# A change to a kernel

A Trainium2 kernel in raw Bass. Each change is traced through the code before it is run; then its result is given, and at the end why.

## The inputs

From the reference program:

~~~python
D_MODEL = 1024
BATCH = 1
SEQ = 1024
DEPTH = 1
DEC_BATCH = 1
DEC_SEQ = 32
PAST_LEN = 2048
CHUNK = 64
N_META = 16
Q_BLOCK = 128
EPS = 1e-6
NEG = -1e30
MLA_HEADS = 8
QK_NOPE = 64
QK_ROPE = 32
V_DIM = 64
Q_LORA = 256
KV_LORA = 128
ROPE_BASE = 10000.0
ATTN_SCALE = (QK_NOPE + QK_ROPE) ** -0.5
MLA_DIM = MLA_HEADS * V_DIM
MLA_COLS = Q_LORA + KV_LORA + QK_ROPE
RWKV_HEADS = 8
RWKV_HEAD = 64
RWKV_DIM = RWKV_HEADS * RWKV_HEAD
DECAY_LORA = 64
AAA_LORA = 64
GATE_LORA = 128
LNX_EPS = 64e-5
RWKV_COLS = 3 * RWKV_DIM + DECAY_LORA + AAA_LORA + GATE_LORA
IN_COLS = MLA_COLS + RWKV_COLS
MIX_DIM = MLA_DIM + RWKV_DIM
D_FF = -(-8 * D_MODEL // (3 * 256)) * 256
kernel_name = 'hymba_mla_rwkv7_streaming_step'
~~~

The reference program's inputs, by name, type and shape:

~~~text
x_prompt: float32 [1, 1024, 1024]
x_sample: float32 [1, 32, 1024]
cache_kv_latent: float32 [1, 2048, 128]
cache_k_rope: float32 [1, 2048, 32]
state_wkv: float32 [1, 8, 64, 64]
state_shift: float32 [1, 1792]
meta_tokens: float32 [16, 1024]
norm_mix_g: float32 [1024]
w_in: float32 [1024, 2208]
q_norm_g: float32 [256]
w_q_up: float32 [256, 768]
kv_norm_g: float32 [128]
w_kv_up: float32 [128, 1024]
qn_nope_g: float32 [64]
qn_rope_g: float32 [32]
kn_nope_g: float32 [64]
kn_rope_g: float32 [32]
attn_out_g: float32 [512]
mu_shift: float32 [1792]
w0: float32 [512]
w2: float32 [64, 512]
a0: float32 [512]
a2: float32 [64, 512]
g2: float32 [128, 512]
k_k: float32 [512]
k_a: float32 [512]
r_k: float32 [8, 64]
lnx_g: float32 [512]
lnx_b: float32 [512]
w_out: float32 [1024, 1024]
norm_ffn_g: float32 [1024]
w_gate: float32 [1024, 2816]
w_up: float32 [1024, 2816]
w_down: float32 [2816, 1024]
~~~

## The kernel

This version passes the check below. Parts that the changes do not touch are left out, as marked.

~~~python
import numpy as np
from contextlib import ExitStack
import concourse.bass as bass
from concourse import mybir
F32 = mybir.dt.float32
ALU = mybir.AluOpType
ACT = mybir.ActivationFunctionType
AX = mybir.AxisListType
P = 128
D = 1024
KD = D // P
SEQ, META, SAMPLE, PAST = 1024, 16, 32, 2048
# ... lines 13 to 15 left out
H = 8
NOPE, ROPE, VD = 64, 32, 64
QKD = NOPE + ROPE
# ... lines 19 to 36 left out
ATTN_SCALE = float(QKD) ** -0.5
# ... lines 38 to 47 left out
CON = {}
_at = 0
for _n, _w in (("ident", P), ("one", 1), ("cum_inc", P), ("cum_exc", P), ("chunk", 2), ("b_mask", 2 * CHUNK),
# ... lines 51 to 55 left out
def constants():
# ... lines 57 to 62 left out
    put("ident", np.eye(P))
# ... lines 64 to 68 left out
    pair = (i % 2 == 0) & (t == i + 1)
# ... lines 70 to 79 left out
    half = ROPE // 2
    inv = np.float32(10000.0) ** (-np.arange(half, dtype=np.float32) / np.float32(half))
    pos = np.zeros((TILES, P), np.float32)
    pos[0, :META] = np.arange(META)
    pos[0, SAMPLE_ROW:SAMPLE_ROW + SAMPLE] = PAST + np.arange(SAMPLE)
    pos[1:] = (META + np.arange(SEQ)).reshape(TILES - 1, P)
    ang = pos.T[:, :, None] * inv[None, None, :]
# ... lines 87 to 89 left out
def bcast(ap, axis, n):
    shape = list(ap.shape)
    shape.insert(axis, n)
    return ap.unsqueeze(axis).broadcast_to(shape)
def layer_inputs(nc, g, io, phase):
    sb, sem = phase.sb, g.sem
# ... lines 96 to 103 left out
    wq = sb("wq", [P, QL // P, H * QKD])
    wkv = sb("wkv", [P, H * (NOPE + VD)])
    k_new = sb("k_new", [QKD, H, SAMPLE])
    q_new = sb("q_new", [QKD, H, SAMPLE])
# ... lines 108 to 134 left out
    qts = area[0:QKD, 1536:2560].rearrange("p (h n) -> p h n", h=H)
    kts = area[0:QKD, 2816:3840].rearrange("p (h n) -> p h n", h=H)
# ... lines 137 to 176 left out
        at = [sum(widths[:i]) for i in range(len(widths) + 1)]
# ... lines 178 to 192 left out
    def score(a, b):
        return sc[:, a:b, :] if a < CT else sc_new.unsqueeze(1)
# ... lines 195 to 197 left out
    def c_(name, rows=slice(0, P)):
        a, w = CON[name]
        return con[rows, a:a + w]
    v_rows = io.v.rearrange("t p h d -> (t p) h d")
    ident = c_("ident")
    heads = lambda ap: ap.rearrange("p (h n) -> p h n", h=H)
    eye8 = bcast(c_("eye"), 1, H)
    half = ROPE // 2
    n_lv = len(LEVELS)
    names = """x_in0 x_in1 con_in s_loaded x_squared xs_ok x_scaled ssq_ps mean_ok rstd_ok ip_ps p_ok sh_in
        lat_ssq st3_ms st3_ok lat_ok kr_ok latT_ps latT_ok xl_ok xk_ok xr_ok xv_ok lw_ok sg_e sg_ok loraT_ps loraT_ok lora_ps
        z_ok az_ok z_e a_e sig_ok a_ok up_ps sqk_ok sqq_ok v_ok kr96_ok gate_ok st24_ms st24_ok k96_ok q96_ok kT_ps qT_ps kts_ok qts_ok
# ... lines 210 to 212 left out
        row_in table_ok st_lat st_kv st_rw st_end init_ok w_sl0 w_sl1 w_sl2 dve_run act_run pool_run dve_once act_once pool_once
        cache_in cnew_in wT_ps wT_ok qn_ps qa_ok qr_ok krT_ps krT_ok kn_ps sq_ok red_ok ms_ok r_ok s_ps
        s1_ok sc_ok ct_ps ct_ok new_ok fill mx_ok end_ps top_ok diag_ok sub_ok e_ok inv_ok pcn_ok pct_ok
# ... lines 216 to 233 left out
    def turned(f):
# ... lines 235 to 241 left out
    def _(sp):
# ... lines 243 to 260 left out
        def last_row(f):
# ... lines 262 to 267 left out
            sp.dma_start(mixed[b][0:1, :], proj[1 - b][r - 1:r, MLA:]).then_inc(s["row_in"], 16)
# ... lines 269 to 290 left out
        def step(t):
# ... lines 292 to 298 left out
            if f < TILES:
# ... lines 300 to 318 left out
                else:
# ... lines 320 to 323 left out
                    sp.dma_start(io.qT[:, :, (f - 1) * P:f * P], qts).then_inc(s["st_kv"], 16)
# ... lines 325 to 338 left out
    def _(pe):
# ... lines 340 to 379 left out
        def transposes_lat(f):
# ... lines 381 to 385 left out
            for j in range(3):
                last = pe.transpose(pb[4][:, j * P:(j + 1) * P], lat[:, j * P:(j + 1) * P], ident)
            last.then_inc(s["latT_ps"], 1)
        def transposes_rw(t):
            pe.wait_ge(s["rw_ok"], t + 1)
            pe.wait_ge(s["GKm_ok"], min(t + 2, TILES))
            for j in range(4):
                last = pe.transpose(pb[5 if t < LAST else 3][:, j * P:(j + 1) * P], yb[:, j * P:(j + 1) * P], ident)
            last.then_inc(s["rwT_ps"], 1)
        def transposes_lora(f):
# ... lines 396 to 401 left out
            pe.transpose(turned(f)[:, 0:P], lw, ident)
            pe.transpose(turned(f)[:, P:2 * P], sg, ident).then_inc(s["loraT_ps"], 1)
# ... lines 404 to 426 left out
        def transposes_k(f):
# ... lines 428 to 432 left out
            for h in range(H):
                last = pe.transpose(pb[4 + h // 4][0:QKD, h % 4 * P:(h % 4 + 1) * P], k96[:, h, :], ident)
            last.then_inc(s["kT_ps"], 1)
        def transposes_q(f):
# ... lines 437 to 439 left out
            for h in range(H):
                last = pe.transpose(pb[6 + h // 4][0:QKD, h % 4 * P:(h % 4 + 1) * P], q96[:, h, :], ident)
# ... lines 442 to 455 left out
        def transposes_x(f):
# ... lines 457 to 462 left out
            for kind, (buf, ok) in enumerate(((aA[f % 2], "A_ok"), (rR, "R_ok"), (aB[f % 2], "B_ok"), (kK[f % 2], "K_ok"))):
                pe.wait_ge(s[ok], f + 1)
                for j in range(4):
                    last = pe.transpose(pb[4 + j][:, kind * P:(kind + 1) * P], buf[:, j * P:(j + 1) * P], ident)
# ... lines 467 to 491 left out
        def blocks(bank, left, right):
            for h in range(H):
                for c in range(2):
                    q = chunk(c)
                    last = mm(bank[q, h * 64:(h + 1) * 64], left[q, h, :], right[q, h, :])
# ... lines 497 to 586 left out
        def sample_setup(t, i):
            if t != LAST - 1:
                return
            if i < 2:
# ... lines 591 to 594 left out
                for x in range(4):
                    h = 4 * i + x
                    last = pe.transpose(pb[0][:, x * P:(x + 1) * P], wkv[:, h * P:(h + 1) * P], ident)
                last.then_inc(s["wT_ps"], 1)
            elif i == 2:
                pe.wait_ge(s["wT_ok"], 2)
                pe.wait_ge(s["cache_in"], 96)
                for x in range(CT // 4):
                    last = pe.transpose(pb[0][:, x * P:(x + 1) * P], krc[:, 4 * x:4 * x + 4, :].rearrange("p a d -> p (a d)"), ident)
# ... lines 604 to 613 left out
        def sample_keys(t, k):
# ... lines 615 to 623 left out
            else:
                pe.wait_ge(s["sq_ok"], k - 1)
# ... lines 626 to 633 left out
            if k % 4 == 3:
# ... lines 635 to 639 left out
                for x in range(4):
                    last = pe.transpose(bank_c[:, x * P:(x + 1) * P], cT[:, 4 * i + x, :], ident)
                last.then_inc(s["ct_ps"], 1)
        def sample_top():
            pe.wait_ge(s["ct_ok"], CT // 4)
            pe.wait_ge(s["mx_ok"], CT + 1)
            for f in range(2):
                last = pe.transpose(bank_c[:, f * P:(f + 1) * P], mx[:, f * P:(f + 1) * P], ident)
            last.then_inc(s["end_ps"], 1)
            pe.wait_ge(s["diag_ok"], 2)
# ... lines 650 to 652 left out
        def sample_mix():
            pe.wait_ge(s["sq_ok"], CT)
# ... lines 655 to 661 left out
        def sample_heads():
            pe.wait_ge(s["pcn_ok"], 2)
            for f in range(2):
                last = pe.transpose(bank_c[:, f * P:(f + 1) * P], pcs[:, f, :], ident)
# ... lines 666 to 672 left out
            for j in range(4):
                last = pe.transpose(banks_b[1][:, j * SAMPLE:(j + 1) * SAMPLE], at_s[:, j * P:(j + 1) * P], ident[0:SAMPLE, 0:SAMPLE])
# ... lines 675 to 778 left out
    def _(act):
        run = Run(act, "act_run")
        copy = lambda out, in_, **k: act.activation(out, in_, ACT.Copy, **k)
        four = lambda bank: bank.rearrange("p (h n) -> p h n", h=4)
        def piece(p, n):
# ... lines 784 to 786 left out
            if n == 0:
# ... lines 788 to 790 left out
                if p >= 2:
                    act.wait_ge(s["sh_in"], shifted(p - 2))
                    act.wait_ge(s["row_in"], 16 * (p - 1))
# ... lines 794 to 828 left out
        def lora_out(f):
# ... lines 830 to 832 left out
            copy(loraT[f % 2][:, :], turned(f)[:, 0:2 * P]).then_inc(s["loraT_ok"], 1)
# ... lines 834 to 864 left out
        def keys_out(f):
# ... lines 866 to 868 left out
            run(copy(kts[:, 0:4, :], four(pb[4][0:QKD, :])))
            copy(kts[:, 4:8, :], four(pb[5][0:QKD, :])).then_inc(s["kts_ok"], 1)
        def queries_out(f):
# ... lines 872 to 877 left out
            run(copy(qts[:, 0:4, :], four(pb[6][0:QKD, :]), scale=g_q[0:QKD, 0:1]))
            last = copy(qts[:, 4:8, :], four(pb[7][0:QKD, :]), scale=g_q[0:QKD, 0:1])
# ... lines 880 to 935 left out
        def sample_squares(t, k):
# ... lines 937 to 941 left out
            act.activation(sqs[k % 2], banks_a[k % 2][:, :], ACT.Square).then_inc(s["sq_ok"], 1)
# ... lines 943 to 1031 left out
    def _(pool):
# ... lines 1033 to 1068 left out
        def mixes_r(f):
# ... lines 1070 to 1072 left out
            if f:
                pool.wait_ge(s["row_in"], 16 * f)
# ... lines 1075 to 1096 left out
        def products(f):
# ... lines 1098 to 1100 left out
            pool.wait_ge(s["a_ok"], f + 1)
# ... lines 1102 to 1126 left out
        def sample_norms(t, first, n):
            if t != LAST:
                return
            for k in range(first, first + n):
                pool.wait_ge(s["ms_ok"], k + 1)
                tt(r8[:, k, :], r8[:, k, :], c_("minus_half")[:, 0:8], ALU.pow).then_inc(s["r_ok"], 1)
# ... lines 1133 to 1135 left out
        pool.memset(g_q[NOPE:QKD, :], 1.0).then_inc(s["pool_once"], 1)
# ... lines 1137 to 1183 left out
    def _(dve):
# ... lines 1185 to 1187 left out
        four = lambda bank: bank.rearrange("p (h n) -> p h n", h=4)
# ... lines 1189 to 1220 left out
        def rope_key(f):
# ... lines 1222 to 1230 left out
            run(tt(kr[:, 0:half], krn[:, 1, 0:half], krn[:, 2, half:], ALU.add))
            named(tt(kr[:, half:], krn[:, 1, half:], krn[:, 2, 0:half], ALU.add), "kr_ok", f + 1)
# ... lines 1233 to 1237 left out
        def mix_lora(f):
# ... lines 1239 to 1241 left out
            if f:
                dve.wait_ge(s["row_in"], 16 * f)
# ... lines 1244 to 1263 left out
        def rates(f):
# ... lines 1265 to 1274 left out
            named(ts(av[:, :], av[:, :], 0.5, 0.5, ALU.mult, ALU.add), "a_ok", f + 1)
# ... lines 1276 to 1303 left out
        def queries(f):
# ... lines 1305 to 1313 left out
            run(tt(rot[:, :, 0:half], rope2[:, 0, :, 0:half], rope2[:, 1, :, half:], ALU.add))
            named(tt(rot[:, :, half:], rope2[:, 0, :, half:], rope2[:, 1, :, 0:half], ALU.add), "q96_ok", f + 1)
# ... lines 1316 to 1416 left out
        def sample_scores(t, k):
            if t != LAST:
                return
            if k < CT:
                if k == 0:
                    dve.wait_ge(s["st_kv"], kv_stored(TILES))
                dve.wait_ge(s["sq_ok"], k + 1)
                named(red(r8[:, k, :], heads(sqs[k % 2])), "red_ok", k + 1)
                ts(r8[:, k, :], r8[:, k, :], 1.0 / NOPE, EPS, ALU.mult, ALU.add).then_inc(s["ms_ok"], 1)
            if k:
                k, B = k - 1, banks_b[(k - 1) % 2]
                dve.wait_ge(s["s_ps"], k + 1)
                dve.wait_ge(s["r_ok"], k + 1)
# ... lines 1430 to 1432 left out
        def sample_top():
            dve.wait_ge(s["end_ps"], TOP)
            named(dve.tensor_reduce(top, bank_c[:, 0:2 * P].rearrange("p (f n) -> p f n", f=2), AX.X, ALU.max), "top_ok", 1)
            for f in range(2):
                ts(diag[:, f, :], ident, top[:, f:f + 1], None, ALU.mult).then_inc(s["diag_ok"], 1)
# ... lines 1438 to 1478 left out
        decayed_bk(0)
        bonus_sum(0)
        x_sum(2)
        x_out(0)
        row_mean(2)
        masks_b(0)
        masks_k(0)
        for t in range(TILES):
            f = t + 1
            level_t(t, 0)
            sample_scores(t, 0)
            lat_means(f)
            if t:
                y_out(t - 1)
            lats(f)
            level_d(t, 0)
            sample_scores(t, 1)
            rope_key(f)
            level_t(t, 1)
            sample_scores(t, 2)
            mix_lora(f)
            level_d(t, 1)
            sample_scores(t, 3)
            mix_key(f)
            level_t(t, 2)
            sample_scores(t, 4)
            lora_add(f)
            level_d(t, 2)
            sample_scores(t, 5)
            key_norm(f)
            rates(f)
            level_t(t, 3)
            sample_scores(t, 6)
            qk_sums(f)
            level_d(t, 3)
            sample_scores(t, 7)
            key_mods(f)
            level_t(t, 4)
            sample_scores(t, 8)
            keys(f)
            queries(f)
            sample_setup(t)
            sample_scores(t, 9)
            absorbed(t)
            sample_scores(t, 10)
            state_in(t, 0)
            sample_scores(t, 11)
            state_out(t, 0)
            x_sum(t + 3)
            decayed_a(f)
            sample_scores(t, 12)
            state_in(t, 1)
            decayed_bk(f)
            row_mean(t + 3)
            sample_scores(t, 13)
            state_out(t, 1)
            bonus_sum(f)
            x_out(f)
            sample_scores(t, 14)
            y_mean(t)
            sample_scores(t, 15)
            sample_scores(t, 16)
            y_var(t)
            masks_b(f)
            masks_k(f)
        sample_top()
        sample_weights()
        y_out(LAST)
        sample_heads()
def prompt_attention(nc, g, io, phase):
    sb, sem, pb, con = phase.sb, g.sem, g.pb, g.con
    QT_N, PAIRS = SEQ // P, H // 2
    qT = [sb(f"qT{i}", [P, SEQ]) for i in range(4)]
    kT = [sb(f"kT{i}", [P, KEYS]) for i in range(4)]
    vh = [sb(f"vh{i}", [P, TILES, VD]) for i in range(4)]
    first = [max(0, P * k - CHUNK) for k in range(TILES)]
    size = [min(P, KEYS - P * k) for k in range(TILES)]
    at = [sum(SEQ - q for q in first[:k]) for k in range(TILES + 1)]
    pT = [sb(f"pT{i}", [P, at[-1]]) for i in range(2)]
    tot = [sb(f"tot{i}", [P, SEQ]) for i in range(2)]
# ... lines 1559 to 1564 stand in the diff
    norm = sb("norm", [P, QT_N])
    diag = sb("diag", [P, QT_N, P])
    ones = sb("ones", [P, P])
    g_attn = sb("g_attn", [P, 4])
    ident = con[:, CON["ident"][0]:CON["ident"][0] + P]
    one = con[:, CON["one"][0]:CON["one"][0] + 1]
    minus_half = con[:, CON["minus_half"][0]:CON["minus_half"][0] + QT_N]
    units_b = []
    for k in range(TILES):
        w = SEQ - first[k]
        n = -(-w // 512)
        units_b += [(k, first[k] + w * j // n, first[k] + w * (j + 1) // n) for j in range(n)]
    through = [max(u for u, (kt, _, _) in enumerate(units_b) if kt <= k) + 1 for k in range(TILES)]
    units_a = []
    for t in range(QT_N):
        w = META + (t + 1) * P
# ... lines 1581 to 1610 stand in the diff
            b = head % 4
            sp.dma_start(qT[b][0:QKD, :], io.qT[:, head, :]).then_inc(s[f"qk_in{b}"], 16)
            sp.dma_start(kT[b][0:QKD, :], io.kT[:, head, :]).then_inc(s[f"qk_in{b}"], 16)
        def load_v(head):
# ... lines 1615 to 1620 stand in the diff
            load_v(head)
        for head in range(2, 4):
            load_qk(head)
            load_v(head)
        sp.dma_start(g_attn[:, :], io.g_attn).then_inc(s["rw_in"], 16)
        sp.dma_start(g.mixT[:, 4:, 0:SEQ], io.rwT[:, :, P:]).then_inc(s["rw_in"], 16)
# ... lines 1627 to 1639 stand in the diff
        def maxima(head):
            b = head % 4
            pe.wait_ge(s[f"qk_in{b}"], head // 4 * 32 + 32)
            for u, (t, _, x, y, _) in enumerate(units_a):
                pos = pos_a(head, u)
                if head >= 2:
                    pe.wait_ge(*before(pos, head // 2 - 1))
                elif pos - 2 * NB >= RING:
# ... lines 1648 to 1665 stand in the diff
                pe.matmul(bank(pos)[0:size[k], 0:y - x], kT[b][:, k * P:k * P + size[k]], qT[b][:, x:y], start=True, stop=True
                          ).then_inc(s["b_ps"], 1)
        def mix(pair, half):
            out, q0 = pb[6 + half], half * HALF
            if half == 0:
                pe.wait_ge(s["b_ok"], (pair + 1) * 2 * NB)
                for head in (2 * pair, 2 * pair + 1):
                    pe.wait_ge(s[f"v_in{head % 4}"], head // 4 * 32 + 32)
            if pair:
                pe.wait_ge(s["rec_ok"], 2 * pair - 1 + half)
            for k in range(TILES):
                q = max(q0, first[k])
                if q >= q0 + HALF:
                    break
                x = at[k] + q - first[k]
                for a in range(2):
                    last = pe.matmul(out[64 * a:64 * a + 64, q - q0:], vh[(2 * pair + a) % 4][0:size[k], k, :],
                                     pT[a][0:size[k], x:x + q0 + HALF - q], start=k == 0, stop=True, skip_group_check=k > 0)
            last.then_inc(s["pv_ps"], 1)
        def sums(pair):
            pe.wait_ge(s["ones_ok"], 1)
            pe.wait_ge(s["tot_ok"], 2 * pair + 2)
            for half in range(2):
                pe.wait_ge(s["raw_ok"], 2 * pair + half + 1)
                for a in range(2):
                    last = pe.matmul(pb[6 + half][64 * a:64 * a + 64, :], ones[:, 0:64], tot[a][:, half * HALF:half * HALF + HALF],
                                     start=True, stop=True)
# ... lines 1693 to 1714 stand in the diff
        pe.wait_ge(s["wo_in"], 32)
        pe.wait_ge(s["rw_in"], 48)
        for u, n in ((0, 0), (0, 1), (0, 2), (1, 0), (1, 1)):
            from_rwkv(u, n)
        pe.wait_ge(s["acc_ok"], PAIRS)
        for t in range(QT_N):
            last = pe.matmul(pb[7][:, t:t + 1], acc[:, t * P:(t + 1) * P], one, start=True, stop=True)
        last.then_inc(s["ss_ps"], 1)
        from_rwkv(1, 2)
        for t in range(QT_N):
            pe.wait_ge(s["diag_ok"], t + 1)
            last = pe.matmul(pb[6 + t // 4][:, t % 4 * P:(t % 4 + 1) * P], ones[:, :], diag[:, t, :], start=True, stop=True)
            if t % 4 == 3:
# ... lines 1728 to 1738 stand in the diff
                act.wait_ge(s["b_ps"], head * NB + u + 1)
                o, src = at[k] - first[k], bank(pos_b(head, u))
                parts = [(x, y, size[k])]
                if x == first[k]:
                    steps = [80] if k == 0 else [16, 80] if k < QT_N else [16]
                    parts = [(x + CHUNK * i, x + CHUNK * i + CHUNK, n) for i, n in enumerate(steps)]
                    if parts[-1][1] < y:
                        parts.append((parts[-1][1], y, size[k]))
                for q, e, n in parts:
                    last = act.activation(p[0:n, o + q:o + e], src[0:n, q - x:e - x], ACT.Exp, scale=ATTN_SCALE)
                last.then_inc(s["b_ok"], 1)
        def raw(pair):
# ... lines 1751 to 1756 stand in the diff
                act.wait_ge(s["acc_ok"], j)
# ... lines 1758 to 1774 stand in the diff
            act.activation(diag[:, t, :], ident, ACT.Copy, scale=norm[:, t:t + 1]).then_inc(s["diag_ok"], 1)
    @block.gpsimd
    def _(pool):
        fixed = 0
        def fix(ap, value):
            nonlocal fixed
            fixed += 1
            pool.memset(ap, value).then_inc(s["fixed"], 1)
            pool.wait_ge(s["fixed"], fixed)
        n_tot = 0
        def step(ins):
            nonlocal n_tot
            n_tot += 1
            ins.then_inc(s["new_ok"], 1)
            pool.wait_ge(s["new_ok"], n_tot)
        def totals(head):
            p, out, pair = pT[head % 2], tot[head % 2], head // 2
            pool.wait_ge(s["b_ok"], head * NB + through[1])
            if pair:
                pool.wait_ge(s["sum_ps"], 2 * pair)
            step(pool.tensor_copy(out[:, 0:CHUNK], p[:, 0:CHUNK]))
            step(pool.tensor_tensor(out[:, CHUNK:], p[:, CHUNK:SEQ], p[:, at[1]:at[2]], ALU.add))
            for k in range(2, QT_N):
                pool.wait_ge(s["b_ok"], head * NB + through[k])
                step(pool.tensor_tensor(out[:, first[k]:], out[:, first[k]:], p[:, at[k]:at[k + 1]], ALU.add))
            pool.wait_ge(s["b_ok"], head * NB + NB)
            k = TILES - 1
            pool.tensor_tensor(out[0:META, first[k]:], out[0:META, first[k]:], p[0:META, at[k]:], ALU.add).then_inc(s["tot_ok"], 1)
            pool.wait_ge(s["tot_ok"], head + 1)
        def add_squares(j):
            pool.wait_ge(s["sq_ok"], j + 1)
            if j:
                pool.tensor_tensor(acc[:, :], acc[:, :], sq[:, :], ALU.add).then_inc(s["acc_ok"], 1)
                pool.wait_ge(s["acc_ok"], j + 1)
            else:
                pool.sem_inc(s["acc_ok"], 1)
        for b in range(4):
            fix(qT[b][QKD:P, :], 0.0)
            fix(kT[b][QKD:P, :], 0.0)
            fix(kT[b][QKD:QKD + 1, :], 1.0)
        for k in range(QT_N):
            for p in pT:
                pool.memset(p[:, at[k]:at[k] + P], 0.0).then_inc(s["fixed"], 1)
        pool.memset(ones[:, :], 1.0).then_inc(s["ones_ok"], 1)
        step(pool.tensor_copy(g.mixT[:, 0:4, SEQ:], g.mix_s[:, :, :]))
        for pair in range(PAIRS):
            totals(2 * pair)
            totals(2 * pair + 1)
            if pair:
                add_squares(pair - 1)
        add_squares(PAIRS - 1)
        pool.wait_ge(s["ms_ok"], 1)
        pool.tensor_tensor(norm[:, :], norm[:, :], minus_half, ALU.pow).then_inc(s["pow_ok"], 1)
    @block.vector
    def _(dve):
        def maxima(head):
            for u, (t, slot, x, y, end) in enumerate(units_a):
                dve.wait_ge(s["a_ps"], head * NA + u + 1)
                w, src = y - x - (CHUNK if end else 0), bank(pos_a(head, u))
                last = dve.tensor_reduce(part[:, t, slot:slot + 1], src[:, 0:w], AX.X, ALU.max)
                if end:
                    last = dve.tensor_reduce(part[CHUNK:P, t, 3:4], src[CHUNK:P, w:y - x], AX.X, ALU.max)
# ... lines 1837 to 1843 stand in the diff
            dve.tensor_scalar(own, own, -1.0, None, ALU.mult).then_inc(s["neg_ok"], 1)
        def outputs(pair, half):
            n, c = 2 * pair + half + 1, slice(half * HALF, half * HALF + HALF)
            dve.wait_ge(s["sum_ps"], n)
            dve.reciprocal(rec[:, c], pb[6 + half][:, :]).then_inc(s["rec_ok"], 1)
            dve.wait_ge(s["rec_ok"], n)
            dve.tensor_tensor(g.mixT[:, pair, c], g.mixT[:, pair, c], rec[:, c], ALU.mult).then_inc(s["o_ok"], 1)
        dve.memset(part[:, :, :], -3.0e38).then_inc(s["part_ok"], 1)
        dve.wait_ge(s["part_ok"], 1)
        maxima(0)
        maxima(1)
        for pair in range(PAIRS):
            if pair < PAIRS - 1:
                maxima(2 * pair + 2)
                maxima(2 * pair + 3)
            for half in range(2):
                outputs(pair, half)
        dve.wait_ge(s["ss_ps"], 1)
        dve.tensor_scalar(norm[:, :], pb[7][:, 0:QT_N], 1.0 / MLA_OUT, EPS, ALU.mult, ALU.add).then_inc(s["ms_ok"], 1)
        dve.wait_ge(s["rw_in"], 48)
        for half in range(2):
            dve.wait_ge(s["bc_ps"], half + 1)
            c = slice(half * HALF, half * HALF + HALF)
            for j in range(4):
                dve.scalar_tensor_tensor(g.mixT[:, j, c], g.mixT[:, j, c], g_attn[:, j:j + 1], pb[6 + half][:, :], ALU.mult, ALU.mult
                                         ).then_inc(s["mix_ok"], 1)
def tail(nc, g, io, phase):
    sb, sem, pb, con = phase.sb, g.sem, g.pb, g.con
    HT = TOK // 2
    NW = HT // 2
    FH, KH = FB // 2, KD // 2
    TT_ = -(-TOK // P)
    width = [min(P, TOK - P * t) for t in range(TT_)]
    ident = con[:, CON["ident"][0]:CON["ident"][0] + P]
    minus_half = con[:, CON["minus_half"][0]:CON["minus_half"][0] + TT_]
    row_ms = sb("row_ms", [P, TT_])
    g_ffn = sb("g_ffn", [P, KD])
    hid_ = sb("hid", [P, FB * TOK])
    hid = hid_[:, :].rearrange("p (k n) -> p k n", k=FB)
    hT = hid[:, 12:20, :]
    acc, hsq = hid[:, 20, :], hid[:, 21, :]
    rb = sb("rb", [P, TOK])
    g11 = sb("g11", [P, NW])
    diag = hid_[:, 9 * TOK:9 * TOK + TT_ * P].rearrange("p (t n) -> p t n", t=TT_)
    ones = hid_[:, 6 * TOK:6 * TOK + P]
    wo = [w[:, :, :] for w in g.wo] + [hid_[:, (7 + i) * TOK:(7 + i) * TOK + KD * P].rearrange("p (k n) -> p k n", k=KD) for i in range(2)]
    u_sum = [sb(f"u_sum{i}", [P, KH * HT]) for i in range(3)]
    wA = [sb(f"wA{i}", [P, 2 * KD * P + 3 * KH * P]) for i in range(2)]
    p1_ = [sb(f"p1_{i}", [P, NW]) for i in range(2)]
    part = [sb(f"part{i}", [P, NW]) for i in range(3)]
    yout = sb("yout", [P, 4, NW])
    th = [yout[:, i, :] for i in range(4)]
    uT = g.mixT
    T1u, T2u, T4u = (x[:, :].rearrange("p (k n) -> p k n", k=KH) for x in u_sum)
    B11u, B12u, B21u, B22u = (uT[:, KH * a:KH * a + KH, HT * c:HT * c + HT] for a in range(2) for c in range(2))
    ab = [w[:, 0:2 * KD * P].rearrange("p (a k n) -> p a k n", a=2, k=KD) for w in wA]
    sw = [w[:, 2 * KD * P:].rearrange("p (s k n) -> p s k n", s=3, k=KH) for w in wA]
    mix_ = uT[:, :, :].rearrange("p k n -> p (k n)")
    T1d, T2d = (mix_[:, i * FH * NW:(i + 1) * FH * NW].rearrange("p (k n) -> p k n", k=FH) for i in range(2))
    sum_w = KH * HT
    T4d = [u_sum[0][:, 0:8 * NW].rearrange("p (k n) -> p k n", k=8), u_sum[1][:, 0:3 * NW].rearrange("p (k n) -> p k n", k=3)]
    S4d = mix_[:, 2 * FH * NW:2 * FH * NW + FH * P].rearrange("p (k n) -> p k n", k=FH)
    hres = mix_[:, 2 * FH * NW + FH * P:2 * FH * NW + FH * P + 4 * NW].rearrange("p (a n) -> p a n", a=4)
    S2d = u_sum[2][:, 0:FH * P].rearrange("p (k n) -> p k n", k=FH)
    S1d = u_sum[1][:, 3 * NW:3 * NW + 10 * P].rearrange("p (k n) -> p k n", k=10), u_sum[2][:, FH * P:12 * P].rearrange("p (k n) -> p k n", k=1)
    Alo, Ahi = (w[:, 0:FB * P].rearrange("p (k n) -> p k n", k=FB) for w in wA)
    names = """x_in0 x_in1 x_in2 g_in in0 in1 in2 in3 lo_read u_hi1 waited zero ps_done h_ok sq_ok acc_ok ssq_ps ms_ok r_ok diag_ok rb_ps rb_ok u_lo u_hi h_st
        t1_ok t2_ok t3_ok t4_ok w_in0 w_in1 s1_ok s2_ok s3_ok s4_ok p1_ps p6_ps p7_ps p5_ps x_ps z_ps w_ps
        p1_ok y_done u3_ok c22_ok x_done z_done w_done th11 th22 th21 th12 c_ok hid_ok
        a11_in a12_in a21_in a22_in e1_ok e2_ok e3_ok e4_ok f1_ok f2_ok f3_ok f4_ok q1_ps q6_ps q7_ps q5_ps q4_ps q2_ps q3_ps
        q1_ok q_u2 q_u3 q_c22 q_x q_z q_w res_in y_ok y_st c22_s c11_ok c21_ok c12_ok y_r""".split()
    s = {n: sem("t_" + n) for n in names}
    block = phase.block()
    UNITS = 2 * FH
    X_PARTS = ((0, 1), (1, 4), (4, KD))
    DOWN = [(nh, j) for nh in range(2) for j in range(KH)]
    @block.sync
    def _(sp):
        def load(u, b):
            sp.dma_start(wo[b], io.w_out[u]).then_inc(s[f"in{b}"], 16)
# ... lines 1924 to 1943 left out
        def rows(j):
            return io.w_down[j]
        for n, (nh, j) in enumerate(DOWN):
# ... lines 1947 to 1951 left out
            sp.dma_start(Alo[:, 0:FH], rows(j)[:, 0:FH]).then_inc(s["a11_in"], 16)
            if n == 0:
                sp.dma_start(Alo[:, FH:], rows(j)[:, FH:]).then_inc(s["a12_in"], 16)
# ... lines 1955 to 1957 left out
            sp.dma_start(Ahi[:, 0:FH], rows(j + KH)[:, 0:FH]).then_inc(s["a21_in"], 16)
# ... lines 1959 to 1961 left out
            sp.dma_start(Ahi[:, FH:], rows(j + KH)[:, FH:]).then_inc(s["a22_in"], 16)
            if n:
                sp.wait_ge(s["q2_ps"], n)
                sp.wait_ge(s["e4_ok"], n)
                sp.dma_start(Alo[:, FH:], rows(j)[:, FH:]).then_inc(s["a12_in"], 16)
# ... lines 1967 to 1987 left out
    def _(pe):
# ... lines 1989 to 2004 left out
        def row_sums():
            pe.wait_ge(s["acc_ok"], KD)
# ... lines 2007 to 2009 left out
        def row_factors():
            pe.wait_ge(s["diag_ok"], TT_)
# ... lines 2012 to 2014 left out
        def product(bank, left, right, depth, done, first=True):
            for k in range(depth):
                ins = pe.matmul(pb[bank][:, 0:NW], left(k), right(k), start=first and k == 0, stop=k == depth - 1,
# ... lines 2018 to 2020 left out
        for u in range(UNITS):
            b = u % 2
            pe.wait_ge(s[f"w_in{b}"], 32 * (u // 2 + 1))
            for nh in range(2):
                it, c = 2 * u + nh, slice(nh * NW, nh * NW + NW)
                X, Y, Z, W = (4 * (it % 2) + i for i in range(4))
                half = lambda t: (lambda k: t[:, k, c])
# ... lines 2028 to 2038 left out
                product(X, left(A11), half(B11u), KH, "p1_ps")
                if it == 0:
# ... lines 2041 to 2043 left out
                    product(W, left(sw[b][:, 0]), half(T1u), KH, "p5_ps")
# ... lines 2045 to 2049 left out
                product(Y, left(sw[b][:, 1]), half(T2u), KH, "p6_ps")
# ... lines 2051 to 2055 left out
                product(Z, left(S3), half(B12u), KH, "p7_ps")
# ... lines 2057 to 2059 left out
                else:
# ... lines 2061 to 2063 left out
                    product(W, left(sw[b][:, 0]), half(T1u), KH, "p5_ps")
                pe.wait_ge(s["p1_ok"], it + 1)
                product(X, left(A12), half(B21u), KH, "x_ps", first=False)
# ... lines 2067 to 2069 left out
                product(Z, left(A22), half(T4u), KH, "z_ps", first=False)
                pe.wait_ge(s["s4_ok"], u + 1)
                pe.wait_ge(s["c22_ok"], it + 1)
                product(W, left(sw[b][:, 2]), half(B22u), KH, "w_ps", first=False)
# ... lines 2074 to 2114 left out
    def _(act):
        def weighted(k, c, ok):
            act.wait_ge(s["h_ok"], 3 * k + 3)
            act.activation(uT[:, k, c], hT[:, k, c], ACT.Copy, scale=g_ffn[:, k:k + 1]).then_inc(s[ok], 1)
# ... lines 2119 to 2127 left out
        for u in range(UNITS):
            for nh in range(2):
# ... lines 2130 to 2132 left out
                act.activation(p1_[it % 2][:, :], pb[X][:, 0:NW], ACT.Copy).then_inc(s["p1_ok"], 1)
                if it == 0:
                    act.wait_ge(s["r_ok"], 1)
                    for t in range(TT_):
                        act.activation(diag[:, t, :], ident, ACT.Copy, scale=row_ms[:, t:t + 1]).then_inc(s["diag_ok"], 1)
# ... lines 2138 to 2148 left out
        for n in range(len(DOWN)):
# ... lines 2150 to 2152 left out
            act.activation(p1_[n % 2][:, :], pb[4 * (n % 2)][:, 0:NW], ACT.Copy).then_inc(s["q1_ok"], 1)
    @block.gpsimd
    def _(pool):
        tt = pool.tensor_tensor
        for u in range(UNITS):
            if u == 2:
                pool.wait_ge(s["ms_ok"], 2)
                tt(row_ms[:, :], row_ms[:, :], minus_half, ALU.pow).then_inc(s["r_ok"], 1)
# ... lines 2161 to 2191 left out
    def _(dve):
# ... lines 2193 to 2208 left out
        def squares(u):
            dve.wait_ge(s["h_ok"], u * 3 + 3)
            named(tt(hsq, hT[:, u, :], hT[:, u, :], ALU.mult), "sq_ok", u + 1)
            named(tt(acc, acc, hsq, ALU.add), "acc_ok", u + 1)
# ... lines 2213 to 2237 left out
        dve.tensor_scalar(row_ms[:, 0:full], pb[6][:, 0:full], 1.0 / D, EPS, ALU.mult, ALU.add).then_inc(s["ms_ok"], 1)
        dve.tensor_scalar(row_ms[0:width[-1], full:], pb[6][0:width[-1], full:TT_], 1.0 / D, EPS, ALU.mult, ALU.add
                          ).then_inc(s["ms_ok"], 1)
# ... lines 2241 to 2349 left out
    def sb(self, name, shape):
        return self.ctx.enter_context(self.nc.sbuf_tensor(name, shape, F32))
# ... lines 2352 to 2357 left out
def hybrid_layer(nc, io):
    with ExitStack() as ctx:
# ... lines 2360 to 2368 left out
        g.con = ctx.enter_context(nc.sbuf_tensor("con", [P, CONS], F32))
# ... lines 2370 to 2380 left out
def kernel(**inputs):
# ... lines 2382 to 2385 left out
    rows = np.zeros((TILES * P, D), np.float32)
    rows[0:META] = a["meta_tokens"]
    rows[SAMPLE_ROW:SAMPLE_ROW + SAMPLE] = a["x_sample"][0]
    rows[P:] = a["x_prompt"][0]
# ... lines 2390 to 2393 left out
    ext = {
        "x_tiles": T(rows.reshape(TILES, P, KD, P).transpose(0, 3, 2, 1)),
# ... lines 2396 to 2400 left out
        "w_q_up": T(a["w_q_up"].reshape(QL // P, P, H * QKD).transpose(1, 0, 2)),
# ... lines 2402 to 2419 left out
    scratch = {"kT": (H, QKD, KEYS), "qT": (H, QKD, SEQ), "v": (TILES, P, H, VD), "rwT": (4, P, TILES * P)}
# ... lines 2421 to 2433 left out
    handles["qT"] = handles["qT"].rearrange("h d n -> d h n")
# ... lines 2435 to 2443 left out
~~~

## The check

Each version is built for the chip and then run in the instruction-level simulator with its race detector on. The run must end, and the outputs must be finite and agree with the reference within bounds. A version can fail by a data race, a semaphore race, a deadlock, NaN or inf, wrong values, a read of memory that it has not written, or a refusal by the build. The simulator fills memory that was never written with NaN and refuses most reads of bytes that still belong to an earlier tile.

## Change 1, to the kernel above

~~~diff
--- before.py
+++ after.py
@@ -1559,6 +1559,7 @@
     v_rows = io.v.rearrange("t p h d -> (t p) h d")
     part = sb("part", [P, QT_N, 4])
     neg_max = sb("neg_max", [P, 2 * QT_N])
+    turned = sb("turned", [2 * QT_N, P])
     rec = sb("rec", [P, SEQ])
     sq = sb("sq", [P, SEQ])
     acc = sb("acc", [P, SEQ])
@@ -1581,30 +1582,31 @@
         n = -(-w // 512)
         cuts = [w * j // n for j in range(n + 1)]
         units_a += [(t, j, cuts[j], cuts[j + 1], j == n - 1) for j in range(n)]
-    NB, NA, NR = len(units_b), len(units_a), 2
-    RING, CYCLE = 6, 2 * (NB + NA + NR)
+    NB, NA, RING = len(units_b), len(units_a), 6
+    CYCLE = 2 * (NB + NA) + 4
+    TURN = CYCLE - 4
     assert CYCLE % RING == 0
     HALF = SEQ // 2
     FIXED = 4 * 3 + 2 * QT_N
     s = {n: sem("a_" + n) for n in """qk_in0 qk_in1 qk_in2 qk_in3 v_in0 v_in1 v_in2 v_in3 rw_in fixed ones_ok b_ps b_ok a_ps a_ok max_ok
-        neg_ok r_ps r_ok pv_ps raw_ok tot_ok sum_ps rec_ok o_ok sq_ok acc_ok ss_ps ms_ok pow_ok diag_ok bc_ps mix_ok part_ok
+        neg_ok turn_ps turned_ok row_in0 row_in1 pv_ps raw_ok tot_ok sum_ps rec_ok o_ok sq_ok acc_ok ss_ps ms_ok pow_ok diag_ok bc_ps mix_ok part_ok
         new_ok wo_in""".split()}
     block = phase.block()
     def pos_b(head, u):
         return head % 2 * NB + u
     def pos_a(head, u):
         return 2 * NB + head % 2 * NA + u
-    def pos_r(head, u):
-        return 2 * NB + 2 * NA + head % 2 * NR + u
     def bank(pos):
         return pb[pos % RING]
     def before(pos, cycle):
         pos, cycle = (pos - RING, cycle) if pos >= RING else (pos - RING + CYCLE, cycle - 1)
+        if pos == TURN:
+            return s["turned_ok"], cycle + 2
+        if pos > TURN:
+            pos -= RING
         if pos < 2 * NB:
             return s["b_ok"], cycle * 2 * NB + pos + 1
-        if pos < 2 * NB + 2 * NA:
-            return s["a_ok"], (cycle + 1) * 2 * NA + pos - 2 * NB + 1
-        return s["r_ok"], (cycle + 1) * 2 * NR + pos - 2 * NB - 2 * NA + 1
+        return s["a_ok"], (cycle + 1) * 2 * NA + pos - 2 * NB + 1
     @block.sync
     def _(sp):
         def load_qk(head):
@@ -1615,6 +1617,11 @@
             b = head % 4
             sp.dma_start(vh[b][:, 0:QT_N, :], v_rows[0:SEQ, head, :].rearrange("(k p) d -> p k d", p=P)).then_inc(s[f"v_in{b}"], 16)
             sp.dma_start(vh[b][0:META, QT_N, :], v_rows[SEQ:KEYS, head, :]).then_inc(s[f"v_in{b}"], 16)
+        def load_rows(head):
+            sp.wait_ge(s["turned_ok"], head // 2 + 1)
+            a = head % 2 * QT_N
+            sp.dma_start(qT[head % 4][QKD:QKD + 1, :].rearrange("o (t p) -> o t p", p=P), turned[a:a + QT_N, :].unsqueeze(0)
+                         ).then_inc(s[f"row_in{head % 2}"], 16)
         for head in range(2):
             load_qk(head)
         for head in range(2):
@@ -1627,13 +1634,22 @@
         sp.dma_start(g.mixT[:, 4:, SEQ:], io.rwT[:, :, SAMPLE_ROW:SAMPLE_ROW + SAMPLE]).then_inc(s["rw_in"], 16)
         for u in range(2):
             sp.dma_start(g.wo[u][:, :, :], io.w_out[u]).then_inc(s["wo_in"], 16)
-        for pair in range(PAIRS - 2):
-            sp.wait_ge(s["b_ps"], (pair + 1) * 2 * NB)
-            for head in range(2 * pair + 4, 2 * pair + 6):
-                load_qk(head)
-            sp.wait_ge(s["pv_ps"], 2 * pair + 2)
-            for head in range(2 * pair + 4, 2 * pair + 6):
-                load_v(head)
+        sp.wait_ge(s["fixed"], FIXED)
+        for head in range(2):
+            load_rows(head)
+        for pair in range(PAIRS - 1):
+            if pair < PAIRS - 2:
+                sp.wait_ge(s["b_ps"], (pair + 1) * 2 * NB)
+                for head in range(2 * pair + 4, 2 * pair + 6):
+                    load_qk(head)
+            for head in range(2 * pair + 2, 2 * pair + 4):
+                load_rows(head)
+            if pair < PAIRS - 2:
+                sp.wait_ge(s["pv_ps"], 2 * pair + 2)
+                for head in range(2 * pair + 4, 2 * pair + 6):
+                    load_v(head)
+        for b in range(2):
+            sp.wait_ge(s[f"row_in{b}"], 16 * PAIRS)
         sp.wait_ge(s["rw_in"], 48)
     @block.tensor
     def _(pe):
@@ -1648,18 +1664,13 @@
                     pe.wait_ge(s["a_ok"], pos - 2 * NB - RING + 1)
                 pe.matmul(bank(pos)[:, 0:y - x], qT[b][0:QKD, t * P:(t + 1) * P], kT[b][0:QKD, x:y], start=True, stop=True
                           ).then_inc(s["a_ps"], 1)
-        def rows(head):
-            pe.wait_ge(s["neg_ok"], head + 1)
-            for u in range(NR):
-                pos = pos_r(head, u)
-                pe.wait_ge(*before(pos, head // 2 - 1))
-                for x in range(4):
-                    c = head % 2 * QT_N + 4 * u + x
-                    last = pe.transpose(bank(pos)[0:1, x * P:(x + 1) * P], neg_max[:, c:c + 1], ident)
-                last.then_inc(s["r_ps"], 1)
+        def turn(pair):
+            pe.wait_ge(s["neg_ok"], 2 * pair + 2)
+            pe.wait_ge(*before(TURN, pair - 1))
+            pe.transpose(bank(TURN)[0:2 * QT_N, 0:P], neg_max[:, :], ident).then_inc(s["turn_ps"], 1)
         def weights(head):
             b = head % 4
-            pe.wait_ge(s["r_ok"], head * NR + NR)
+            pe.wait_ge(s[f"row_in{head % 2}"], 16 * (head // 2) + 16)
             for u, (k, x, y) in enumerate(units_b):
                 pos = pos_b(head, u)
                 pe.wait_ge(*before(pos, head // 2))
@@ -1693,22 +1704,18 @@
                 last.then_inc(s["sum_ps"], 1)
         maxima(0)
         maxima(1)
-        pe.wait_ge(s["fixed"], FIXED)
-        rows(0)
-        rows(1)
+        turn(0)
         for pair in range(PAIRS):
             weights(2 * pair)
             weights(2 * pair + 1)
             if pair < PAIRS - 1:
                 maxima(2 * pair + 2)
+                maxima(2 * pair + 3)
             mix(pair, 0)
+            if pair < PAIRS - 1:
+                turn(pair + 1)
             mix(pair, 1)
-            if pair < PAIRS - 1:
-                maxima(2 * pair + 3)
             sums(pair)
-            if pair < PAIRS - 1:
-                rows(2 * pair + 2)
-                rows(2 * pair + 3)
         def from_rwkv(u, n):
             for k in range(4, KD):
                 pe.matmul(pb[3 * u + n][:, 0:TN], g.wo[u][:, k, :], g.mixT[:, k, n * TN:(n + 1) * TN], start=k == 4, stop=k == KD - 1)
@@ -1728,11 +1735,12 @@
                 last.then_inc(s["bc_ps"], 1)
     @block.scalar
     def _(act):
-        def rows(head):
-            for u in range(NR):
-                act.wait_ge(s["r_ps"], head * NR + u + 1)
-                act.activation(qT[head % 4][QKD:QKD + 1, u * 512:(u + 1) * 512], bank(pos_r(head, u))[0:1, :], ACT.Copy
-                               ).then_inc(s["r_ok"], 1)
+        def turned_out(pair):
+            act.wait_ge(s["turn_ps"], pair + 1)
+            if pair:
+                for b in range(2):
+                    act.wait_ge(s[f"row_in{b}"], 16 * pair)
+            act.activation(turned[:, :], bank(TURN)[0:2 * QT_N, 0:P], ACT.Copy).then_inc(s["turned_ok"], 1)
         def weights(head):
             p = pT[head % 2]
             for u, (k, x, y) in enumerate(units_b):
@@ -1751,6 +1759,8 @@
             for half in range(2):
                 act.wait_ge(s["pv_ps"], 2 * pair + half + 1)
                 act.activation(g.mixT[:, pair, half * HALF:half * HALF + HALF], pb[6 + half][:, :], ACT.Copy).then_inc(s["raw_ok"], 1)
+                if half == 0 and pair < PAIRS - 1:
+                    turned_out(pair + 1)
         def squares(j):
             act.wait_ge(s["o_ok"], 2 * j + 2)
             if j:
@@ -1758,17 +1768,13 @@
             out = sq if j else acc
             act.activation(out[:, :], g.mixT[:, j, 0:SEQ], ACT.Square).then_inc(s["sq_ok"], 1)
         act.wait_ge(s["fixed"], FIXED)
-        rows(0)
-        rows(1)
+        turned_out(0)
         for pair in range(PAIRS):
             weights(2 * pair)
             weights(2 * pair + 1)
             raw(pair)
             if pair:
                 squares(pair - 1)
-            if pair < PAIRS - 1:
-                rows(2 * pair + 2)
-                rows(2 * pair + 3)
         squares(PAIRS - 1)
         act.wait_ge(s["pow_ok"], 1)
         for t in range(QT_N):
@@ -1837,7 +1843,7 @@
                 last.then_inc(s["a_ok"], 1)
             dve.wait_ge(s["a_ok"], head * NA + NA)
             if head >= 2:
-                dve.wait_ge(s["r_ps"], (head - 1) * NR)
+                dve.wait_ge(s["turn_ps"], head // 2)
             own = neg_max[:, head % 2 * QT_N:(head % 2 + 1) * QT_N]
             dve.tensor_reduce(own, part[:, :, :], AX.X, ALU.max).then_inc(s["max_ok"], 1)
             dve.wait_ge(s["max_ok"], head + 1)
~~~

### Trace

1. Hunks in order.
 - SBUF adds `turned` [16, 128].
 - `pos_r` and NR go. CYCLE becomes 2*(NB+NA)+4, TURN = CYCLE-4, and `before` is rewritten. Semaphores r_ps and r_ok go; turn_ps, turned_ok, row_in0 and row_in1 come.
 - SP gains `load_rows`, a DMA from `turned` to row 96 of qT. Its loop is extended, with a wait on `fixed` and final waits on row_in.
 - PE: `rows` becomes `turn` (one transpose). `weights` waits on row_in. Both maxima now precede `mix`, and `turn` sits between the two mix halves.
 - ACT: `rows` becomes `turned_out`, called inside `raw`.
 - DVE: the neg_max guard becomes turn_ps.

2. Constants. `SEQ - first[k]` is 1024, 960, 832, 704, 576, 448, 320, 192, 64, so the units number 2,2,2,2,2,1,1,1,1 and NB = 14. For units_a, w is 144, 272, 400, 528, 656, 784, 912, 1040, giving 1,1,1,2,2,2,2,3 and NA = 14. CYCLE = 60, TURN = 56, 60 % 6 = 0. The old cycle was also 60.

3. Does the ring still guard each bank? Weights use 0..27, maxima 28..55, turn 56 (bank 2); 57..59 stay empty.
 - Weights pos 0, cycle 0: 54 in cycle -1, a_ok >= 27, bank 0.
 - pos 1: 55, a_ok >= 28, bank 1.
 - pos 2: 56, turned_ok >= -1+2 = 1, bank 2.
 - pos 3, 4, 5: 57..59 become 51..53, a_ok >= 24, 25, 26, banks 3, 4, 5; the real last users are units 51..53.
 - Cycle 3, pos 2: turned_ok >= 4, which is turn(3).
 - `before(TURN, pair-1)`: pos 50, a_ok >= 28*pair+23, bank 2.
 - Maxima pos 28: pos 22, b_ok >= 28*cycle+23, bank 4.
 Every wait names the last reader of its bank.

4. `turn`. `neg_max[:, :]` is [128, 16], so the transpose yields [16, 128], 512 bytes per partition in one bank. `pe.wait_ge(s["neg_ok"], 2 * pair + 2)` covers both heads, hence all 16 columns. Does DVE overwrite neg_max too early? Heads 2 and 3 wait turn_ps >= 1, heads 4 and 5 >= 2, heads 6 and 7 >= 3. Each value needs the preceding pair's transpose to finish. The guard holds.

5. `turned`. ACT may read PSUM and write SBUF, fp32 on both sides. turned_out(pair) waits row_in0 and row_in1 >= 16*pair, so both DMA reads of the previous pair have landed before the overwrite. SP waits turned_ok >= head//2+1 before each read. Each row semaphore has one DMA in flight, since the next needs the next turned_ok. Its full 16 is therefore unambiguous, which is the concern in the Trainium skill's DMA: Bandwidth & Descriptors about two DMAs sharing a semaphore.

6. qT row 96. First writer: `fix(qT[b][QKD:P, :], 0.0)`; SP waits FIXED = 12+16 = 28. PE lost its own wait on fixed, but the wait on row_in reaches it through SP, covering kT's rows 96..127 as well. Head 4 reuses qT[0]: load_rows(4) runs in iteration 1, after iteration 0 waited b_ps >= 28, so weights(0) and weights(1) have read. Heads 6 and 7 come after b_ps >= 56. load_qk writes rows 0..95 only, and maxima reads rows 0..95 only, so neither meets the row DMA.

7. Contents. Row a+t of `turned` holds tile t's negated maxima, and qT[96, t*128+p] receives turned[a+t, p]. That matches the old column c = head%2*8 + 4u + x.

8. The operand `turned[a:a + QT_N, :].unsqueeze(0)`: [1, 8, 128], with a leading size-1 dim and the partition step in dim 1. The Trainium skill's DMA rules warn that an SBUF-side pattern stepping partitions in a non-leading dim mis-addresses. Does it bite here? The leading dim has count 1. The only dim that moves between partitions is the slowest one with a count above 1, unlike the page's `(k p) f -> p k f` case, where real partition and block dims coexist. Whether the leading 1 is dropped in lowering is not settled by a printed line. If it is kept, the read runs along one partition into the next tensor. This is an open risk and not an established failure. The destination has its single partition in dim 0 and stays legal.

9. Waits removed with `rows`. Old ACT `rows(2p+2)` followed PE `sums(p)`, which waits tot_ok; that protected pT from ACT's next exponentials while Pool reads it. Is this lost? ACT weights(2) waits b_ps >= 29, and PE issues that matmul after sums(0)'s `pe.wait_ge(s["tot_ok"], 2 * pair + 2)`. The order survives. The mix reads of pT are covered by raw's pv_ps >= 2.

10. Deadlock, pair 0. PE: turn(0) needs neg_ok 2; ACT turned_out(0); SP rows 0 and 1; PE weights; maxima(2) and (3) need a_ok from DVE, which runs both before outputs(0). mix(0,0) needs b_ok 28. turn(1) needs neg_ok 4. ACT raw half 0 waits pv_ps 1, then turn_ps 2 and row_in 16. mix(0,1) needs nothing from that copy. SP iteration 0: b_ps 28, load_qk(4,5), turned_ok 2, rows 2 and 3, pv_ps 2, load_v(4,5).

11. Middle and last. Pair 1: weights(2) has its rows; maxima(4) has qk_in0 64 from iteration 0; DVE passes outputs(0) because sums(0) was issued earlier. mix(1,0) needs rec_ok 1. turn(2) needs neg_ok 6. SP iteration 1 waits b_ps 56, turned_ok 3, pv_ps 4. Iteration 2 waits only turned_ok 4. weights(6) waits row_in0 >= 64, which equals the final SP wait 16*PAIRS. Pair 3 issues no turn and ACT none. No cycle appears.

12. Banks and space. mix and sums use banks 6 and 7; turn uses 2. `from_rwkv` reuses 0..5 after sums(3), whose tot_ok 8 implies b_ok 112. `turned` adds 512 bytes per partition, and the two net semaphores are few; the total allocation code is not printed.

13. Weighing: ring, buffer reuse and queue orders all close. The riskiest new access is the row DMA out of `turned`. `sp.wait_ge(s["turned_ok"], head // 2 + 1)` closes its timing, while its partition-in-dim-1 pattern remains the one doubt, leaning legal because dim 0 has count 1. The forecast is a pass; if that pattern is taken literally, a read past the row or a wrong bias would be the failure.

Verdict before the run: it passes the check (chance of passing: 68 in 100).

### Result

The version was refused by the build.

~~~text
ValueError: I-9645: neuron-cc cannot compile the DMA traced at kernel.py:1623. Its source access pattern on turned is [[1, 1], [64, 16], [1, 64]] ([step, count] in elements, after Bass reshaped it to match the other side), starting at element 0. Dim 0 has a step of 1, but dim 0 on SB visits partitions, which are 128 elements apart in this tensor. To stay inside one partition, make that partition dim 0 with a count of 1 and put the steps in later dims, for example tile[p : p + 1, :].rearrange("o (a b) -> o a b", b=...). To visit several partitions, step a multiple of 128 elements, or issue one DMA for each step of dim 0.
  line 2444, in kernel: r = _run(nc, [arrays], core_ids=[0]).results[0]
~~~

## Trying a fix

Step 8 found this fault. The message's source on `turned`, `[[1, 1], [64, 16], [1, 64]]`, is its kept leading size-1 dim before the 1,024 elements, regrouped as 16 by 64. Dim 0 steps 1, where partitions lie 128 elements apart.

~~~diff
--- before.py
+++ after.py
@@ -1621,6 +1621,7 @@
             sp.wait_ge(s["turned_ok"], head // 2 + 1)
             a = head % 2 * QT_N
-            sp.dma_start(qT[head % 4][QKD:QKD + 1, :].rearrange("o (t p) -> o t p", p=P), turned[a:a + QT_N, :].unsqueeze(0)
-                         ).then_inc(s[f"row_in{head % 2}"], 16)
+            for t in range(QT_N):
+                sp.dma_start(qT[head % 4][QKD:QKD + 1, t * P:(t + 1) * P], turned[a + t:a + t + 1, :]
+                             ).then_inc(s[f"row_in{head % 2}"], 16)
         for head in range(2):
             load_qk(head)
@@ -1650,5 +1651,5 @@
                     load_v(head)
         for b in range(2):
-            sp.wait_ge(s[f"row_in{b}"], 16 * PAIRS)
+            sp.wait_ge(s[f"row_in{b}"], 16 * QT_N * PAIRS)
         sp.wait_ge(s["rw_in"], 48)
     @block.tensor
@@ -1671,5 +1672,5 @@
         def weights(head):
             b = head % 4
-            pe.wait_ge(s[f"row_in{head % 2}"], 16 * (head // 2) + 16)
+            pe.wait_ge(s[f"row_in{head % 2}"], 16 * QT_N * (head // 2 + 1))
             for u, (k, x, y) in enumerate(units_b):
                 pos = pos_b(head, u)
@@ -1740,5 +1741,5 @@
             if pair:
                 for b in range(2):
-                    act.wait_ge(s[f"row_in{b}"], 16 * pair)
+                    act.wait_ge(s[f"row_in{b}"], 16 * QT_N * pair)
             act.activation(turned[:, :], bank(TURN)[0:2 * QT_N, 0:P], ACT.Copy).then_inc(s["turned_ok"], 1)
         def weights(head):
~~~

Each of the eight DMAs per head reads one partition of `turned` and writes 128 elements of row 96, so dim 0 is a single partition on both sides. A head now adds 128 to its row semaphore, and all three waits scale with it, to 512 at the end. The next pair's increments follow ACT's full wait, so no count is ambiguous. The remaining risks are a fault that the build refusal hid and a build rule on short single-partition copies. Both look smaller than the cure. Chance of passing: 85 in 100.

The patched version passed the check.

The run confirms that eight one-partition DMAs per head build and pass the check, with all three `row_in` waits scaled; the patched version was not run on a chip. The patch cures the fault and adds no order beyond the change's own. It gives up the single DMA per head: 64 row DMAs replace 8. Eight DMAs now share a row semaphore, which is sound because every wait asks for the full total.

## Why change 1 failed

The deciding rule is that a DMA takes the partitions of an SBUF operand from dim 0 alone, whatever that dim's count; the Trainium skill (DMA: Bandwidth & Descriptors) states it, and the build enforced it here. Before the change no DMA wrote this row: PE transposed each column into `bank(pos)[0:1, x * P:(x + 1) * P]`, and ACT copied one partition, `bank(pos_r(head, u))[0:1, :]`, into row 96.

On a chip. The build refuses this version, so no program exists and nothing reaches a chip.

The trace in hindsight. Step 8 found the operand and the right warning, then weighed them wrongly. It read the count of 1 in the leading dim as a likely exemption and called the pattern "an open risk and not an established failure". The warning has no such exception: the only one that it makes is for a destination walked through a DGE shape register, and here `unsqueeze(0)` puts a source's step over 8 partitions in dim 1.

Step 13 carried this on as "leaning legal because dim 0 has count 1", and named a read past the row or a wrong bias as the failure instead of a refusal. The patched version keeps the ring, the buffer guards and the engine order of steps 3 to 6 and 9 to 11, and it passed with them. Step 7's mapping is the one that the separate row copies now deliver.

To carry over. When one DMA reads or writes several SBUF partitions, write out the [step, count] list of each SBUF side and check that the partition step is in dim 0. An `unsqueeze(0)` that moves it to dim 1 breaks the rule even though the new dim has count 1.
